# A change to a kernel

A Trainium2 kernel in raw Bass. Each change is traced through the code before it is run; then its result is given, and at the end why.

## The inputs

From the reference program:

~~~python
D_MODEL = 1024
BATCH = 1
SEQ = 256
DEPTH = 2
N_MIXERS = 2
N_RET_LAYERS = (DEPTH + 1) // 2
N_MLA_LAYERS = DEPTH // 2
MIX_WIDTH = D_MODEL
MEM_LEN = 256
MEM_HEADS = 4
MEM_HEAD_DIM = 64
MEM_WIDTH = MEM_HEADS * MEM_HEAD_DIM
TOK_WIDTH = MIX_WIDTH - MEM_WIDTH
RET_HEADS = 6
RET_DK = 128
RET_DV = TOK_WIDTH // RET_HEADS
RET_CHUNK = 128
RET_IN = 4 * TOK_WIDTH + MEM_WIDTH
MLA_HEADS = 6
MLA_NOPE = 64
MLA_ROPE = 32
MLA_DV = TOK_WIDTH // MLA_HEADS
MLA_Q_RANK = 256
MLA_KV_RANK = 128
MLA_IN = MLA_Q_RANK + MLA_KV_RANK + MLA_ROPE + MEM_WIDTH
MLA_SCALE = (MLA_NOPE + MLA_ROPE) ** -0.5
Q_BLOCK = 128
D_FF = 2816
FFN_RES_WEIGHT = 0.5
ROPE_THETA = 10000.0
NORM_EPS = 1e-6
MIX_WIDTH_2 = D_MODEL
ATTN_HEADS = 8
ATTN_HEAD_DIM = 64
ATTN_DIM = ATTN_HEADS * ATTN_HEAD_DIM
CONV_DIM = D_MODEL // 4
CONV_WIDTH = 3
POOL_WINDOWS = (2, 4, 8, 16)
N_POOL_GROUPS = len(POOL_WINDOWS)
POOL_DIM = D_MODEL // 4
POOL_GD = POOL_DIM // N_POOL_GROUPS
RMS_EPS = 1e-6
def setup_inputs(seed=0):
    out = dict(first_inputs(seed))
    for name, value in second_inputs(seed + 1).items():
        if name != "x":
            out[name + "_2"] = value
    return out
def setup_inputs(seed=0):
    import zlib
    import numpy as np
    out = dict(_drawn_inputs(seed))
    spreads = {}
    factors = {'mem_norm': 6.028,
     'ret_head_norm': 7.554,
     'mla_q_norm': 4.536,
     'mla_kv_norm': 3.075,
     'pool_scale_2': 3.431}
    for name, (base, spread) in spreads.items():
        noise = np.random.default_rng([zlib.crc32(name.encode()), seed]).standard_normal(out[name].shape)
        drawn = base * np.exp(spread * noise) if base else spread * noise
        out[name] = __import__('jax').numpy.asarray(drawn.astype(out[name].dtype))
    for name, factor in factors.items():
        out[name] = (out[name] * factor).astype(out[name].dtype)
    return out
~~~

## The kernel

This version passes the check below. Parts that the changes do not touch are left out, as marked.

~~~python
import math
from contextlib import ExitStack
import numpy as np
import concourse.bass as bass
from concourse import mybir
P = 128
S = 256
T = S // P
D = 1024
KD = D // P
FF = 2816
SLOT = 2048
SC = SLOT // KD
RING = 3
CHUNKS = FF // SC
EPS = 1e-6
HEADS_R, HEADS_M, NOPE, ROPE, DV = 6, 6, 64, 32, 128
QR, KVR = 256, 128
QKW = NOPE + ROPE
MH, MD = 4, 64
# ... lines 21 to 24 left out
N_MEM, N_FFN, N_RET, N_MLA, N_STICK, N_WO = 4, 3 * CHUNKS, 13, 5, 10, 4
# ... lines 26 to 42 left out
WO_ORDER = {"ret": (0, 1, 3, 2), "mla": (3, 0, 1, 2), "stick": (0, 3, 2, 1)}
# ... lines 44 to 70 left out
def build(nc, ins, out):
# ... lines 72 to 74 left out
    with ctx:
        sb = lambda name, shape, dt=f32: ctx.enter_context(nc.sbuf_tensor(name, shape, dt))
        ps = lambda name, n: ctx.enter_context(nc.psum_tensor(name, [P, n], f32))
        sem = lambda name: ctx.enter_context(nc.semaphore(name))
        raw = sb("raw", [P, RING, SLOT])
        w_hi = sb("w_hi", [P, RING, SLOT], f32r)
        w_lo = sb("w_lo", [P, RING, SLOT], f32r)
# ... lines 82 to 85 left out
        m_hi = sb("m_hi", [P, KD, S], f32r)
        m_lo = sb("m_lo", [P, KD, S], f32r)
# ... lines 88 to 92 left out
        stat = sb("stat", [P, 32])
# ... lines 94 to 106 left out
        ident = cst("ident")
# ... lines 108 to 110 left out
            def take(self, *shape):
                n = int(np.prod(shape))
                v = big[:, self.at:self.at + n]
                self.at += n
                assert self.at <= BIG
                if len(shape) == 2:
                    v = v.rearrange("p (a b) -> p a b", a=shape[0])
                if len(shape) == 3:
                    v = v.rearrange("p (a b c) -> p a b c", a=shape[0], b=shape[1])
                return v
# ... lines 121 to 141 left out
        c_nat = am.take(T, QR + KVR)
        kr = am.take(T, ROPE)
# ... lines 144 to 155 left out
        pool_a, pool_b, pool_c, pool_e = (as_.take(2, S) for _ in range(4))
        small = sb("small", [P, 2, 8])
        pool_w = sb("pool_w", [P, 2, P])
        c_gain = sb("c_gain", [P, QR + KVR])
# ... lines 160 to 169 left out
        gate_banks = ps("gate_banks", 1024)
        bank0, bank1 = up_banks[:, 0:512], up_banks[:, 512:1024]
        bank6, bank7 = gate_banks[:, 0:512], gate_banks[:, 512:1024]
# ... lines 173 to 179 left out
        early = (mid[0:2], mid[2:4], [bank6, bank7])
        late = tuple([b[:, :] for b in pair] for pair in ((bank0, bank1), (bank6, bank7), (bank6, bank7)))
        raw_in = [sem(f"raw_in{r}") for r in range(RING)]
        hi_ready, lo_ready = sem("hi_ready"), sem("lo_ready")
        slot_done, first_half = sem("slot_done"), sem("first_half")
# ... lines 185 to 188 left out
        square, update = sem("square"), sem("update")
# ... lines 190 to 196 left out
        const_in, x_in, small_in = sem("const_in"), sem("x_in"), sem("small_in")
# ... lines 198 to 204 left out
        evac = sem("evac")
# ... lines 206 to 212 left out
        c_ss, c_rs, c_xn = sem("c_ss"), sem("c_rs"), sem("c_xn")
        c_turned, c_hi_done, c_lo_done = sem("c_turned"), sem("c_hi_done"), sem("c_lo_done")
# ... lines 215 to 219 left out
        pool_d, pool_mm, pool_hi, pool_lo = sem("pool_d"), sem("pool_mm"), sem("pool_hi"), sem("pool_lo")
# ... lines 221 to 225 left out
        for kind in SUBLAYERS:
# ... lines 227 to 361 left out
        SMALL_FIRST = 7 * 16
        SMALL_STICK = 8 * 16
        @block.tensor
        def _(pe):
            mm, tr = nc.tensor.matmul, nc.tensor.transpose
            def take(n, at=None):
                pe.wait_ge(lo_ready, (n if at is None else at) + 1)
# ... lines 369 to 482 left out
            def down_of(n, k0, t, hi, lo, first, end, halves=range(2)):
                r, ts = n % RING, slice(t * P, (t + 1) * P)
                for j in range(2):
                    for part, (a, w) in enumerate(((hi, w_hi), (hi, w_lo), (lo, w_hi))):
                        for c in halves:
                            last = mm(down[t][:, c * 512:(c + 1) * 512], a[:, k0 + j, ts],
                                      w[:, r, j * D + c * 512:j * D + (c + 1) * 512],
                                      start=(first and j == 0 and part == 0), stop=(end and j == 1 and part == 2))
                return last
            def gemm_down(n, k0, first, at=None, second=lambda: None):
                take(n, at)
                for t in range(T):
                    if t == T - 1:
                        second()
                    last = down_of(n, k0, t, m_hi, m_lo, first, False)
                last.then_inc(slot_done, 1)
# ... lines 499 to 547 left out
            def soft_step(heads, i, banks=early):
                if i < len(heads):
                    scores(heads[i], banks)
                if 0 <= i - 2 < len(heads):
                    prob_turn(heads[i - 2], banks)
                if 0 <= i - 3 < len(heads):
                    head_out(heads[i - 3], banks)
# ... lines 555 to 589 left out
            evacs = [0]
# ... lines 591 to 603 left out
            cols_of(2, next_bank(), m_hi, m_lo).then_inc(slot_done, 1)
# ... lines 605 to 608 left out
            cols_of(3, bank, m_hi, m_lo, tiles=(1,)).then_inc(slot_done, 1)
            pe.wait_ge(evac, evacs[0] - 1)
            ffns, sticks = 0, 0
            for u, kind in enumerate(SUBLAYERS):
                b = first_slot[u]
                if kind == "ffn":
                    e, g0, g1 = CHUNKS * ffns, (CHUNKS - 1) * ffns, (CHUNKS - 2) * ffns
                    first_slots(u + 1, b, gemm_bank, second=lambda: pe.wait_ge(evac, evacs[0]))
# ... lines 617 to 645 left out
                if kind == "ret":
# ... lines 647 to 649 left out
                    for j in range(2, N_RET):
# ... lines 651 to 654 left out
                        for half in range(2):
# ... lines 656 to 659 left out
                            if half == 1:
                                last.then_inc(slot_done, 1)
                            at = (j, half)
                            if at == (4, 0):
                                pe.wait_ge(evac, N_MEM + 4)
                            if at in SOFT_AT:
                                soft_step(mem, SOFT_AT[at])
# ... lines 667 to 671 left out
                    b += N_RET
                elif kind == "mla":
                    first_slots(u + 1, b, [next_bank() for t in range(T)])
                    gemm_cols(b + 2, next_bank())
                    mem = list(mem_heads(1, MH))
# ... lines 677 to 692 stand in the diff
                        for c in range(2):
# ... lines 694 to 699 stand in the diff
                        t, c = i // 3, i % 3
                        pe.wait_ge(*((uq_out, i + 1) if i < 2 else (ukv_out, i - 1)))
                        last = gemm_rows_into(b + 4, gemm_bank[i % 2][:, 0:third], t, (2,), 3 * third, c * third, third, c_hi, c_lo)
                        last.then_inc(ukv_mm if i < 5 else slot_done, 1)
                        if i == 1:
                            pe.wait_ge(uq_out, 4)
                        if i % 2 == 1:
                            soft_step(mem, 3 + i // 2)
# ... lines 708 to 732 left out
                else:
                    c0 = 4 * sticks
                    def pair_logits(s):
                        wait(pe, s_min, c0 + s - 1)
# ... lines 737 to 743 left out
                    def pair_sums(s):
                        pe.wait_ge(s_lk, c0 + s + 1)
                        if c0 + s == 0:
                            pe.wait_ge(const_in, 16)
                        tri, ones = cst("tri"), cst("ones")
                        for g in range(2):
                            lk, z = z_lk[:, g, :], mid[2 * (s % 2) + g]
                            mm(z[:, 0:S], tri, lk[:, 0:S], start=False, stop=True, skip_group_check=True)
                            mm(z[:, P:S], ones, lk[:, S:CAUSAL], start=False, stop=True, skip_group_check=True)
                            last = mm(z[:, S:CAUSAL], tri, lk[:, S:CAUSAL], start=False, stop=True, skip_group_check=True)
                        last.then_inc(s_cs, 1)
                    def pair_out(s):
                        pe.wait_ge(s_exp, c0 + s + 1)
                        wait(pe, s_lo, c0 + s - 1)
# ... lines 758 to 768 left out
                    def half_slot(j, tile, bank):
# ... lines 770 to 772 left out
                        if tile == 1:
                            last.then_inc(slot_done, 1)
                    bank = next_bank()
                    half_slot(4, 0, bank)
                    pe.wait_ge(evac, evacs[0] - 1)
# ... lines 778 to 780 left out
                    pair_sums(0)
# ... lines 782 to 786 left out
                    pair_sums(1)
                    pe.wait_ge(evac, evacs[0] - 1)
                    pair_logits(2)
                    half_slot(7, 1, bank)
                    pair_out(1)
                    gemm_cols(b + 8, next_bank())
                    pair_sums(2)
# ... lines 794 to 820 stand in the diff
                def stick_ready(i):
                    s, count = ((pool_lo, 2 * sticks), (conv_lo, sticks), (s_lo, 4 * sticks))[i]
                    pe.wait_ge(s, count)
                def mla_ready(i):
                    pe.wait_ge(a_lo, 2 * MH + 2 * (i + 1))
                ready = {"ret": wo_ready, "stick": stick_ready, "mla": mla_ready}[kind]
                ready(0)
                gemm_down(b + 1, 2 * WO_ORDER[kind][1], False, second=second_of_next)
                if kind == "mla":
                    soft_step(main, 7, late)
                    soft_step(main, 8, late)
                down_tail(b + 2, [2 * k for k in WO_ORDER[kind][2:]], u + 2, lambda i: ready(i + 1))
        @block.scalar
        def _(sc):
            act_fn = nc.scalar.activation
            link = linker(sc, act_link)
            def square_sum(src, dst, s, scale, bias):
                junk_free()
                act_fn(junk[:, 0:src.shape[1]], src, ACT.Square, scale=scale, accum_out=dst).then_inc(square, 1)
                squares[0] += 1
                junk_free()
                act_fn(dst, dst, ACT.Copy, bias=bias).then_inc(s, 1)
# ... lines 843 to 848 left out
            def high(n, at=None, base=None, width=SLOT):
                m = n if at is None else at
                if at is None:
                    sc.wait_ge(raw_in[n % RING], 16 * (n // RING + 1))
                    wait(sc, slot_done, n - RING + 1)
                else:
                    i, n0 = base
                    sc.wait_ge(raw_in[n0 % RING], i * 16 + 16 * (n0 // RING + 1))
                    sc.wait_ge(slot_done, m - RING + 1)
                r = n % RING
                act_fn(w_hi[:, r, 0:width], raw[:, r, 0:width], ACT.Copy).then_inc(hi_ready, 1)
# ... lines 860 to 874 left out
            def pre_high_half(p, t, c):
                dst = m_hi if p == 0 else h_hi
                sc.wait_ge(turned, 4 * p + 2 * t + c + 1)
                act_fn(dst[:, 4 * c:4 * c + 4, t * P:(t + 1) * P],
                       (bank6, bank7)[c][:, :].rearrange("p (k t) -> p k t", k=4), ACT.Copy).then_inc(h_hi_done, 1)
# ... lines 880 to 882 left out
            def first_high(c):
                sc.wait_ge((w0_half_in, raw_in[0])[c], 16)
                h = slice(c * SLOT // 2, (c + 1) * SLOT // 2)
                act_fn(w_hi[:, 0, h], raw[:, 0, h], ACT.Copy).then_inc((w0_half_hi, hi_ready)[c], 1)
            def post_half(u, t, c):
                if (t, c) == (T - 1, 1):
                    sc.wait_ge(slot_done, first_slot[u] + SLOTS_OF[SUBLAYERS[u]])
                else:
                    sc.wait_ge(down_done, 3 * u + 2 * t + c + 1)
                half = 1.0 if u % 3 == 1 else 0.5
# ... lines 893 to 897 left out
                if c == 0:
                    act_fn(parts[0], parts[0], ACT.Copy, bias=EPS / half ** 2).then_inc(square, 1)
# ... lines 900 to 920 left out
            evacs = [0]
            def copy_out(n, dst, func=ACT.Copy, scale=1.0, width=SC):
                sc.wait_ge(slot_done, n + 1)
                src = gemm_bank[evacs[0] % 2][:, :].rearrange("p (a b) -> p a b", a=2)[:, :, 0:width]
                act_fn(dst, src, func, scale=scale).then_inc(evac, 1)
                evacs[0] += 1
            def first_out(t, n, p, dsts):
                sc.wait_ge(*((first_half, p + 1) if t == 0 else (slot_done, n + 2)))
                if p:
                    sc.wait_ge(pre_rs, 2 * p + t + 1)
                bank = gemm_bank[evacs[0] % 2]
                for dst, s, c0, c1 in dsts:
                    at = side_of(n, s) * SC
                    last = act_fn(dst, bank[:, at + c0:at + c1], ACT.Copy, scale=scale_of(t) if p else 1.0)
                last.then_inc(evac, 1)
                evacs[0] += 1
            def rows_out(n, u, dsts, func=ACT.Copy):
                sc.wait_ge(slot_done, n + 1)
# ... lines 939 to 943 left out
                last.then_inc(evac, 1)
                evacs[0] += 1
            def head_high(head, banks=early):
                a, _, parts, k = head
                sc.wait_ge(a_out, a + 1)
                act_fn(m_hi[parts, k, :], banks[2][a % 2][parts, 0:S], ACT.Copy).then_inc(a_hi, 1)
            def head_exp(head, banks=early):
# ... lines 951 to 953 left out
                for t in range(T):
                    act_fn(prob[:, a % 2, t * S:(t + 1) * S], banks[0][a % 2][:, t * S:(t + 1) * S], ACT.Exp, bias=sm[:, a % 2, t, 1:2],
                           scale=scale_of(t) if scale is None else scale, accum_out=sm[:, a % 2, t, 2:3]).then_inc(a_exp, 1)
            def prob_copy(head, banks=early):
                a = head[0]
                sc.wait_ge(a_turned, a + 1)
                wait(sc, a_out, a - 1)
                act_fn(prob_T[:, a % 2, :], banks[1][a % 2], ACT.Copy).then_inc(a_probT, 1)
# ... lines 962 to 970 stand in the diff
            for t in range(T):
                pre_sum(0, t)
            for c in range(2):
# ... lines 974 to 978 left out
            for n in range(N_MEM):
                if n == 3:
                    pre_high(1, 0)
                if n < 2:
                    first_out(n, 0, 0, [(mv[:, s, n, :], s, 0, SC) for s in range(2)])
# ... lines 984 to 994 left out
            ffns, sticks = 0, 0
            for u, kind in enumerate(SUBLAYERS):
                b = first_slot[u]
                if kind == "ffn":
                    e, g0, g1 = CHUNKS * ffns, (CHUNKS - 1) * ffns, (CHUNKS - 2) * ffns
                    def side(parts, dst, s, n):
                        sc.wait_ge(slot_done, n)
# ... lines 1002 to 1005 left out
                    def act_high(i, k0=0):
                        sc.wait_ge(prod_done, e + 1 + i)
                        act_fn(m_hi[:, k0:k0 + 2, :], act.rearrange("p (a b) -> p a b", a=2), ACT.Copy).then_inc(act_hi_done, 1)
                    wait(sc, prod_done, e)
                    at = side_of(b, 0) * SC
                    for t in range(T):
                        sc.wait_ge(*((first_half, u + 2) if t == 0 else (slot_done, b + 2)))
# ... lines 1013 to 1019 left out
                    act_fn(m_hi[:, 2:4, :], turn_bank.rearrange("p (a b) -> p a b", a=2), ACT.Copy).then_inc(act_hi_done, 1)
# ... lines 1021 to 1047 left out
                else:
                    if kind == "ret":
# ... lines 1050 to 1064 left out
                        for j in range(N_RET):
                            steps((j, 0))
                            if 4 <= j < 10:
                                sc.wait_ge(slot_done, b + j + 1)
# ... lines 1069 to 1071 left out
                                act_fn(rope_sw[64:P, :], bank[0:64, :], ACT.Copy).then_inc(evac, 1)
                                evacs[0] += 1
                            elif j < 2:
                                first_out(j, b, u + 1, [(r_v[:, j, s * SC:(s + 1) * SC], s, 0, SC) for s in range(2)])
                                if j == 1:
                                    row_copy()
                            elif j < 3:
                                rows_out(b + j, u, [(r_v[:, :, j * SC:(j + 1) * SC], 0, SC)])
                            elif j == 3:
# ... lines 1081 to 1084 left out
                                sc.wait_ge(expo_ready, HEADS_R)
                                for h in (2 * j - 2, 2 * j - 1):
                                    act_fn(decay[:, h, :], decay[:, h, :], ACT.Exp).then_inc(decay_ready, 1)
                            steps((j, 1))
# ... lines 1089 to 1105 stand in the diff
                        soft_step(mem, 0)
                        soft_step(mem, 1)
                        half = HEADS_M * QKW // 2
                        sc.wait_ge(slot_done, b + 4)
                        for t in range(T):
                            for c in range(2):
                                act_fn(q_nat[:, t, c * half:(c + 1) * half], uq_banks[2 * t + c][:, 0:half], ACT.Copy).then_inc(uq_out, 1)
                        high(b + 5)
                        third = HEADS_M * (NOPE + DV) // 3
                        def kv_out(i):
# ... lines 1116 to 1118 left out
                            else:
                                sc.wait_ge(slot_done, b + 5)
                            act_fn(kv_nat[:, t, c * third:(c + 1) * third], gemm_bank[i % 2][:, 0:third], ACT.Copy).then_inc(ukv_out, 1)
                        def qk_copy(i):
                            sc.wait_ge(qk_turned, i + 1)
                            dst = (mq_T if i < 3 else mk2_T)[0:QKW, 2 * (i % 3):2 * (i % 3) + 2, :]
                            act_fn(dst, qk_banks[i][0:QKW, :].rearrange("p (a b) -> p a b", a=2), ACT.Copy).then_inc(qk_T, 1)
                        for i in range(6):
                            if i % 2 == 0:
                                soft_step(mem, 2 + i // 2)
                            kv_out(i)
                        soft_step(mem, 5)
                        for i in range(3):
                            qk_copy(i)
                        soft_step(mem, 6)
                        soft_step(mem, 7)
                        for i in range(3, 6):
                            qk_copy(i)
# ... lines 1137 to 1143 stand in the diff
                        b += N_MLA
                    else:
                        c0 = 4 * sticks
                        for j in range(2):
                            first_out(j, b, u + 1, [(s_v[:, j, s * SC:(s + 1) * SC], s, 0, SC) for s in range(2)])
# ... lines 1149 to 1153 left out
                        evacs[0] += N_STICK - 2
                        def pair_exp(s):
                            sc.wait_ge(s_min, c0 + s + 1)
                            wait(sc, s_out, c0 + s)
                            act_fn(z_a, z_abs, ACT.Exp).then_inc(s_exp, 1)
                        def pair_high(s):
                            sc.wait_ge(s_out, c0 + s + 1)
                            act_fn(m_hi[:, s, :], (bank6, bank7)[s % 2][:, 0:S], ACT.Copy).then_inc(s_hi, 1)
                        def pair_log(s):
                            sc.wait_ge(s_z, c0 + s + 1)
                            z = down[s % 2][:, :].rearrange("p (a b) -> p a b", a=2)[:, :, 0:CAUSAL]
                            if s:
                                sc.wait_ge(s_exp, c0 + s)
                            act_fn(z_abs, z, ACT.Abs).then_inc(s_abs, 1)
                            sc.wait_ge(s_abs, 3 * (c0 + s) + 1)
                            act_fn(z_abs, z_abs, ACT.Exp, scale=-1.0).then_inc(s_abs, 1)
                            sc.wait_ge(s_abs, 3 * (c0 + s) + 2)
                            wait(sc, s_lk, c0 + s)
# ... lines 1172 to 1189 left out
                        sc.wait_ge(small_in, SMALL_FIRST + SMALL_STICK * (sticks + 1))
                        sc.wait_ge(pool_mm, sticks + 1)
                        for j in range(2):
                            act_fn(m_hi[:, 6 + j, :], bank0[:, j * S:(j + 1) * S], ACT.Copy, scale=small[:, j, 3:4]).then_inc(pool_hi, 1)
                        sc.wait_ge(conv_done, 2 * (sticks + 1))
                        act_fn(m_hi[:, 4:6, :], conv_y, ACT.Copy).then_inc(conv_hi, 1)
                        pair_high(3)
                        sticks += 1
                        b += N_STICK
                    if kind != "mla":
                        high(b + 3)
                    if kind == "ret":
# ... lines 1202 to 1204 left out
        def _(ve):
            v = nc.vector
            link = linker(ve, dve_link)
            def low(n, at=None, width=SLOT):
# ... lines 1209 to 1214 stand in the diff
                r, h, q = n % RING, slice(SLOT // 2, 3 * SLOT // 4), slice(3 * SLOT // 4, SLOT)
                v.tensor_tensor(w_lo[:, r, h], raw[:, r, h], w_hi[:, r, h].bitcast(f32), ALU.subtract).then_inc(low_mid, 1)
                v.tensor_tensor(w_lo[:, r, q], raw[:, r, q], w_hi[:, r, q].bitcast(f32), ALU.subtract).then_inc(lo_ready, 1)
            def pre_scale(p, t):
# ... lines 1219 to 1223 left out
                for c in range(2):
                    h = slice(c * 512, (c + 1) * 512)
# ... lines 1226 to 1237 left out
            def pre_low(p, t):
                hi, lo = (m_hi, m_lo) if p == 0 else (h_hi, h_lo)
                for c in range(2):
                    ve.wait_ge(h_hi_done, 4 * p + 2 * t + c + 1)
                    sl = (slice(None), slice(4 * c, 4 * c + 4), slice(t * P, (t + 1) * P))
                    v.tensor_tensor(lo[sl], (bank6, bank7)[c][:, :].rearrange("p (k t) -> p k t", k=4),
                                    hi[sl].bitcast(f32), ALU.subtract).then_inc(h_lo_done, 1)
# ... lines 1245 to 1251 left out
            def post_add(u, t):
                ve.wait_ge(post_rs, 2 * u + t + 1)
                for c in range(2):
                    h = slice(c * 512, (c + 1) * 512)
                    ve.wait_ge(update, 4 * u + 2 * t + c + 1)
                    v.scalar_tensor_tensor(x[:, t, h], upd[:, h], stat[:, 12 + t:13 + t], x[:, t, h], ALU.mult, ALU.add).then_inc(x_new, 1)
# ... lines 1258 to 1280 left out
            def head_low(head, banks=early):
                a, _, parts, k = head
                ve.wait_ge(a_hi, a + 1)
                v.tensor_tensor(m_lo[parts, k, :], banks[2][a % 2][parts, 0:S], m_hi[parts, k, :].bitcast(f32),
                                ALU.subtract).then_inc(a_lo, 1)
# ... lines 1286 to 1303 left out
            def soft_step(heads, i, banks=early):
                if 0 <= i - 4 < len(heads):
                    head_low(heads[i - 4], banks)
                if i < len(heads):
                    head_max(heads[i], banks)
                if 0 <= i - 1 < len(heads):
                    head_norm(heads[i - 1])
# ... lines 1311 to 1355 left out
            ffns, sticks = 0, 0
            for u, kind in enumerate(SUBLAYERS):
# ... lines 1358 to 1429 left out
                else:
                    if kind == "ret":
# ... lines 1432 to 1454 left out
                        def pair_low(p):
                            ve.wait_ge(m_hi_done, p + 1)
                            v.tensor_tensor(m_lo[:, 2 * p:2 * p + 2, :], (bank6, bank7)[p % 2][:, :].rearrange("p (k t) -> p k t", k=2),
                                            m_hi[:, 2 * p:2 * p + 2, :].bitcast(f32), ALU.subtract).then_inc(m_lo_done, 1)
# ... lines 1459 to 1476 left out
                        for j in range(N_RET):
# ... lines 1478 to 1487 left out
                            low(b + j + 2)
                            if 4 <= j < 10:
                                ve.wait_ge(slot_done, b + j + 1)
# ... lines 1491 to 1493 left out
                                ve.wait_ge(evac, N_MEM + j + 1)
# ... lines 1495 to 1497 left out
                            steps((j, 1))
                        pair_low(1)
                        low(b + 15)
# ... lines 1501 to 1507 stand in the diff
                            at = S + 16 * t
                            c = trig[:, 0:1, at:at + 16].broadcast_to([P, heads, 16])
                            s = trig[:, 1:2, at:at + 16].broadcast_to([P, heads, 16])
                            v.tensor_tensor(tmp[0], x1, c, ALU.mult)
                            v.tensor_tensor(tmp[1], x2, s, ALU.mult)
                            v.tensor_tensor(tmp[2], x1, s, ALU.mult)
# ... lines 1514 to 1528 stand in the diff
                        ve.wait_ge(c_hi_done, 2)
                        v.tensor_tensor(c_lo[:, 2, :], bank7[:, 0:S], c_hi[:, 2, :].bitcast(f32), ALU.subtract).then_inc(c_lo_done, 1)
                        mem = mem_heads(MH)
                        main = [(2 * MH + h, QKW ** -0.5, slice(0, P), h) for h in range(HEADS_M)]
                        soft_step(mem, 0)
                        soft_step(mem, 1)
                        for t in range(T):
                            ve.wait_ge(uq_out, 2 * t + 2)
                            q = q_nat[:, t, :].rearrange("p (h d) -> p h d", h=HEADS_M)
                            rotate(q[:, :, NOPE:NOPE + 16], q[:, :, NOPE + 16:QKW], t, HEADS_M)
                            if t == 0:
                                soft_step(mem, 2)
                        v.tensor_copy(k_nat[:, 0, 0:1], q_nat[:, 0, 0:1]).then_inc(qk_ready, 1)
                        soft_step(mem, 3)
                        low(b + 5)
                        soft_step(mem, 4)
                        soft_step(mem, 5)
                        ve.wait_ge(ukv_out, 6)
                        ve.wait_ge(qk_ready, 1)
                        for t in range(T):
                            k = k_nat[:, t, :].rearrange("p (h d) -> p h d", h=HEADS_M)
                            kv = kv_nat[:, t, :].rearrange("p (h d) -> p h d", h=HEADS_M)
                            v.tensor_copy(k[:, :, 0:NOPE], kv[:, :, 0:NOPE])
                            last = v.tensor_copy(k[:, :, NOPE:QKW], kr[:, t:t + 1, :].broadcast_to([P, HEADS_M, ROPE]))
                        last.then_inc(qk_ready, 1)
                        soft_step(mem, 6)
# ... lines 1555 to 1563 stand in the diff
                        b += N_MLA
                    else:
                        c0 = 4 * sticks
                        outs = 4 + N_RET + 3 + N_STICK * sticks
                        places = (None, None, s_q[:, 0:2, :], s_k[:, 0:2, :], pool_p,
                                  s_q[:, 2:4, :], s_k[:, 2:4, :], gate_b, gate_c, conv_h)
                        def slot_out(j):
                            ve.wait_ge(slot_done, b + j + 1)
                            ve.wait_ge(evac, outs + j)
# ... lines 1573 to 1575 left out
                            v.scalar_tensor_tensor(places[j], src, AD ** -0.5 if j in (2, 5) else 1.0,
                                                   row_scale[:, :].unsqueeze(1).broadcast_to([P, 2, S]), ALU.mult, ALU.mult).then_inc(evac, 1)
# ... lines 1578 to 1583 left out
                        def pair_min(s):
                            ve.wait_ge(s_cs, c0 + s + 1)
# ... lines 1586 to 1589 left out
                        def pair_low(s):
                            ve.wait_ge(s_hi, c0 + s + 1)
                            v.tensor_tensor(m_lo[:, s, :], (bank6, bank7)[s % 2][:, 0:S], m_hi[:, s, :].bitcast(f32), ALU.subtract).then_inc(s_lo, 1)
                        def pair_keep(s):
                            ve.wait_ge(s_abs, 3 * (c0 + s) + 3)
# ... lines 1595 to 1628 left out
                        ve.wait_ge(evac, 4 + N_RET + 3 + 10 * (sticks + 1))
                        ve.wait_ge(small_in, SMALL_FIRST + SMALL_STICK * (sticks + 1))
# ... lines 1631 to 1634 left out
                        ve.wait_ge(pool_hi, 2 * (sticks + 1))
                        for j in range(2):
                            v.scalar_tensor_tensor(m_lo[:, 6 + j, :], bank0[:, j * S:(j + 1) * S], small[:, j, 3:4],
                                                   m_hi[:, 6 + j, :].bitcast(f32), ALU.mult, ALU.subtract).then_inc(pool_lo, 1)
# ... lines 1639 to 1650 left out
        def _(gp):
            g = nc.gpsimd
            link = linker(gp, pool_link)
            half = minus_half
            def pre_root(p, t):
                gp.wait_ge(pre_ss, 2 * p + t + 1)
                g.tensor_tensor(stat[:, 4 + t:5 + t], stat[:, t:t + 1], half[:, 0:1], ALU.pow).then_inc(pre_rs, 1)
            def post_root(u, t):
                gp.wait_ge(post_ss, 2 * u + t + 1)
                g.tensor_tensor(stat[:, 12 + t:13 + t], stat[:, 8 + t:9 + t], half[:, 0:1], ALU.pow).then_inc(post_rs, 1)
            def load_gain(buf, s, src):
                gp.dma_start(buf[:, :], src.partition_broadcast(P)).then_inc(s, 16)
            def low_first_half(u):
                n = first_slot[u + 1] + 1
                gp.wait_ge(hi_ready, n + 1)
                gp.wait_ge(slot_done, n - RING + 1)
                r, h = n % RING, slice(0, SLOT // 2)
                g.tensor_tensor(w_lo[:, r, h], raw[:, r, h], w_hi[:, r, h].bitcast(f32), ALU.subtract).then_inc(low_begun, 1)
# ... lines 1669 to 1671 left out
            def load_pre_gain(p):
                wait(gp, pre_xn, 4 * p)
                load_gain(pre_gain, pre_in, gain_row(p - 1, 0))
            def load_post_gain(u):
                wait(gp, x_new, 4 * u)
                load_gain(post_gain, post_in, gain_row(u, 1))
            load_gain(post_gain, pre_in, ins["mem_norm"])
            g.memset(half[:, :], -0.5).then_inc(half_set, 1)
            gp.wait_ge(half_set, 1)
            for t in range(T):
                pre_root(0, t)
            gp.wait_ge(w0_half_hi, 1)
            h = slice(0, SLOT // 2)
            g.tensor_tensor(w_lo[:, 0, h], raw[:, 0, h], w_hi[:, 0, h].bitcast(f32), ALU.subtract).then_inc(w0_half_lo, 1)
            gp.wait_ge(pre_in, 16)
# ... lines 1687 to 1689 left out
            gp.wait_ge(const_in, 16)
            gp.wait_ge(small_in, SMALL_FIRST)
            for h in range(HEADS_R):
# ... lines 1693 to 1697 left out
                gp.wait_ge(expo_ready, h + 1)
            g.memset(pool_w[:, :, :], 0.0).then_inc(pool_w_zero, 1)
            gp.wait_ge(pre_xn, 4)
            load_post_gain(0)
            load_pre_gain(2)
            gp.wait_ge(trig_ready, 2)
            g.tensor_scalar(trig[:, 1, 0:S], trig[:, 1, 0:S], cst("sign"), None, ALU.mult).then_inc(table_ready, 1)
            sticks = 0
            for u, kind in enumerate(SUBLAYERS):
                if kind == "ret":
                    for j in range(6):
                        gp.wait_ge(rope_swapped, j + 1)
                        gp.wait_ge(evac, N_MEM + 4 + j + 1)
                        gp.wait_ge(trig_scaled, 1)
                        link(g.tensor_tensor(rope_sw[:, :].rearrange("p (a b) -> p a b", a=2), rope_sw[:, :].rearrange("p (a b) -> p a b", a=2),
                                             trig[:, 1:2, 0:S].broadcast_to([P, 2, S]), ALU.mult))
                        gp.wait_ge(rope_cos, j + 1)
# ... lines 1715 to 1717 left out
                    for p in range(3):
                        gp.wait_ge(evac, N_MEM + 11 + p)
                        c = slice(p * SC, (p + 1) * SC)
                        for t in range(T):
                            last = g.tensor_tensor(r_g[:, t, c], r_g[:, t, c], hgain[:, c], ALU.mult)
                        last.then_inc(g_scaled, 1)
                        gp.wait_ge(r_var, p + 1)
# ... lines 1725 to 1732 stand in the diff
                    sums = [pool_p, pool_a, pool_b, pool_a, pool_b]
                    for i, w in enumerate(WINDOWS):
                        src, dst, sh = sums[i], sums[i + 1], w // 2
                        g.tensor_copy(dst[:, :, 0:sh], src[:, :, 0:sh])
                        link(g.tensor_tensor(dst[:, :, sh:S], src[:, :, sh:S], src[:, :, 0:S - sh], ALU.add))
                        o = slice(64 * (i % 2), 64 * (i % 2) + 64)
                        link(g.tensor_copy(pool_c[o, i // 2, :], dst[o, i // 2, :]))
                    link(g.tensor_tensor(pool_c, pool_c, cst("poolrc").rearrange("p (a b) -> p a b", a=2), ALU.mult))
                    g.tensor_tensor(pool_e, pool_c, pool_p, ALU.subtract).then_inc(pool_d, 1)
                    sticks += 1
# ... lines 1743 to 1767 left out
~~~

## The check

Each version is built for the chip and then run in the instruction-level simulator with its race detector on. The run must end, and the outputs must be finite and agree with the reference within bounds. A version can fail by a data race, a semaphore race, a deadlock, NaN or inf, wrong values, a read of memory that it has not written, or a refusal by the build. The simulator fills memory that was never written with NaN and refuses most reads of bytes that still belong to an earlier tile.

## Change 1, to the kernel above

~~~diff
--- before.py
+++ after.py
@@ -677,16 +677,18 @@
                     main = [(2 * MH + h, mq_T[0:QKW, h, :], mk2_T[0:QKW, h, :],
                              lambda kt, h=h: kv_nat[:, kt, h * (NOPE + DV) + NOPE:(h + 1) * (NOPE + DV)], (0, P))
                             for h in range(HEADS_M)]
-                    pe.wait_ge(c_xn, 2)
-                    for t in range(T):
-                        for k in range(3):
-                            bank, kk = (bank6, k) if k < 2 else (bank7, 0)
-                            last = tr(bank[:, kk * S + t * P:kk * S + (t + 1) * P], c_nat[:, t, k * P:(k + 1) * P], ident)
-                    last.then_inc(c_turned, 1)
+                    for bank, ks in ((bank6, (0, 1)), (bank7, (2,))):
+                        for t in range(T):
+                            if bank is bank6:
+                                pe.wait_ge(c_xn, t + 1)
+                            for k in ks:
+                                kk = k % 2
+                                last = tr(bank[:, kk * S + t * P:kk * S + (t + 1) * P], c_nat[:, t, k * P:(k + 1) * P], ident)
+                        last.then_inc(c_turned, 1)
                     pe.wait_ge(evac, evacs[0])
                     soft_step(mem, 0)
                     soft_step(mem, 1)
-                    pe.wait_ge(c_lo_done, 2)
+                    pe.wait_ge(c_lo_done, 1)
                     take(b + 3)
                     half = HEADS_M * QKW // 2
                     for t in range(T):
@@ -694,6 +696,7 @@
                             last = gemm_rows_into(b + 3, uq_banks[2 * t + c][:, 0:half], t, range(2), 2 * half, c * half, half, c_hi, c_lo)
                     last.then_inc(slot_done, 1)
                     soft_step(mem, 2)
+                    pe.wait_ge(c_lo_done, 2)
                     take(b + 4)
                     third = HEADS_M * (NOPE + DV) // 3
                     for i in range(6):
@@ -794,27 +797,30 @@
                     pair_logits(3)
                     gemm_cols(b + 9, next_bank())
                     pair_out(2)
-                    pair_sums(3)
-                    pe.wait_ge(evac, evacs[0])
-                    pe.wait_ge(pool_d, sticks + 1)
-                    pe.wait_ge(small_in, SMALL_FIRST + SMALL_STICK * (sticks + 1))
-                    for j in range(2):
-                        last = mm(bank0[:, j * S:(j + 1) * S], pool_w[:, j, :], pool_e[:, j, :], start=True, stop=True)
-                    last.then_inc(pool_mm, 1)
                     pe.wait_ge(s_lo, c0 + 2)
                     sticks += 1
                     b += N_STICK
                 def second():
                     if kind == "stick":
+                        pair_sums(3)
+                        pe.wait_ge(evac, evacs[0])
+                        pe.wait_ge(pool_d, sticks)
+                        pe.wait_ge(small_in, SMALL_FIRST + SMALL_STICK * sticks)
+                        for j in range(2):
+                            last = mm(bank0[:, j * S:(j + 1) * S], pool_w[:, j, :], pool_e[:, j, :], start=True, stop=True)
+                        last.then_inc(pool_mm, 1)
                         pe.wait_ge(s_min, 4 * sticks)
-                    elif kind == "mla":
-                        soft_step(main, 2, late)
-                gemm_down(b, 2 * WO_ORDER[kind][0], True, second=second)
+                if kind == "mla":
+                    take(b)
+                    for i, (t, c) in enumerate(((0, 0), (0, 1), (1, 0), (1, 1))):
+                        last = down_of(b, 2 * WO_ORDER[kind][0], t, m_hi, m_lo, True, False, (c,))
+                        if i == 3:
+                            last.then_inc(slot_done, 1)
+                        soft_step(main, 2 + i, late)
+                else:
+                    gemm_down(b, 2 * WO_ORDER[kind][0], True, second=second)
                 if kind == "stick":
                     pair_out(3)
-                if kind == "mla":
-                    for i in range(3, 6):
-                        soft_step(main, i, late)
                 def second_of_next():
                     if kind == "mla":
                         soft_step(main, 6, late)
@@ -962,9 +968,11 @@
             def soft_step(heads, i, banks=early):
                 if 0 <= i - 4 < len(heads):
                     head_high(heads[i - 4], banks)
+                if banks is late and 0 <= i - 2 < len(heads):
+                    prob_copy(heads[i - 2], banks)
                 if i < len(heads):
                     head_exp(heads[i], banks)
-                if 0 <= i - 2 < len(heads):
+                if banks is early and 0 <= i - 2 < len(heads):
                     prob_copy(heads[i - 2], banks)
             def mem_heads(a0):
                 return [(a0 + h, None, slice(64 * (h % 2), 64 * (h % 2) + 64), 6 + h // 2) for h in range(MH)]
@@ -1089,17 +1097,20 @@
                             high(b + j + 3)
                         b += N_RET
                     elif kind == "mla":
+                        def squares_of(t):
+                            sc.wait_ge(evac, evacs[0])
+                            square_sum(c_nat[:, t, 0:QR], stat[:, 16 + 2 * t:17 + 2 * t], c_ss, QR ** -0.5, EPS)
+                            square_sum(c_nat[:, t, QR:QR + KVR], stat[:, 17 + 2 * t:18 + 2 * t], c_ss, KVR ** -0.5, EPS)
                         first_out(0, b, u + 1, [(c_nat[:, 0, 0:QR], 0, 0, QR), (c_nat[:, 0, QR:QR + KVR], 1, 0, KVR), (kr[:, 0, :], 1, KVR, KVR + ROPE)])
+                        squares_of(0)
+                        first_out(1, b, u + 1, [(c_nat[:, 1, 0:QR], 0, 0, QR), (c_nat[:, 1, QR:QR + KVR], 1, 0, KVR), (kr[:, 1, :], 1, KVR, KVR + ROPE)])
+                        squares_of(1)
                         high(b + 3, width=2 * HEADS_M * QKW)
-                        first_out(1, b, u + 1, [(c_nat[:, 1, 0:QR], 0, 0, QR), (c_nat[:, 1, QR:QR + KVR], 1, 0, KVR), (kr[:, 1, :], 1, KVR, KVR + ROPE)])
-                        sc.wait_ge(evac, evacs[0])
-                        for t in range(T):
-                            square_sum(c_nat[:, t, 0:QR], stat[:, 16 + t:17 + t], c_ss, QR ** -0.5, EPS)
-                            square_sum(c_nat[:, t, QR:QR + KVR], stat[:, 18 + t:19 + t], c_ss, KVR ** -0.5, EPS)
                         high(b + 4, width=HEADS_M * (NOPE + DV))
                         copy_out(b + 2, qm_T, scale=MD ** -0.5)
                         sc.wait_ge(c_turned, 1)
                         act_fn(c_hi[:, 0:2, :], bank6[:, :].rearrange("p (a b) -> p a b", a=2), ACT.Copy).then_inc(c_hi_done, 1)
+                        sc.wait_ge(c_turned, 2)
                         act_fn(c_hi[:, 2, :], bank7[:, 0:S], ACT.Copy).then_inc(c_hi_done, 1)
                         mem = mem_heads(MH)
                         main = [(2 * MH + h, QKW ** -0.5, slice(0, P), h) for h in range(HEADS_M)]
@@ -1137,7 +1148,7 @@
                         high(b + 6)
                         for i in range(len(main) + 4):
                             soft_step(main, i, late)
-                            if i == 1:
+                            if i == 5:
                                 high(b + 7)
                             if i == 6:
                                 high(b + 8)
@@ -1209,6 +1220,10 @@
                 ve.wait_ge(hi_ready, (n if at is None else at) + 1)
                 r = n % RING
                 v.tensor_tensor(w_lo[:, r, 0:width], raw[:, r, 0:width], w_hi[:, r, 0:width].bitcast(f32), ALU.subtract).then_inc(lo_ready, 1)
+            def low_of(n, c0, c1):
+                ve.wait_ge(hi_ready, n + 1)
+                r, h = n % RING, slice(c0, c1)
+                return v.tensor_tensor(w_lo[:, r, h], raw[:, r, h], w_hi[:, r, h].bitcast(f32), ALU.subtract)
             def low_second_half(n):
                 ve.wait_ge(hi_ready, n + 1)
                 ve.wait_ge(low_begun, U_OF[n])
@@ -1501,7 +1516,6 @@
                         gate_pair(2)
                         b += N_RET
                     elif kind == "mla":
-                        low(b + 3, width=2 * HEADS_M * QKW)
                         def rotate(x1, x2, t, heads):
                             n = heads * 16
                             tmp = [rt[:, j, 0:n].rearrange("p (a b) -> p a b", a=heads) for j in range(4)]
@@ -1514,15 +1528,15 @@
                             link(v.tensor_tensor(tmp[3], x2, c, ALU.mult))
                             v.tensor_tensor(x1, tmp[0], tmp[1], ALU.subtract)
                             link(v.tensor_tensor(x2, tmp[2], tmp[3], ALU.add))
-                        ve.wait_ge(evac, N_MEM + N_RET + 2)
                         for t in range(T):
+                            ve.wait_ge(evac, N_MEM + N_RET + 1 + t)
                             rotate(kr[:, t:t + 1, 0:16], kr[:, t:t + 1, 16:32], t, 1)
-                        ve.wait_ge(c_rs, 1)
-                        for t in range(T):
-                            v.scalar_tensor_tensor(c_nat[:, t, 0:QR], c_nat[:, t, 0:QR], stat[:, 24 + t:25 + t], c_gain[:, 0:QR], ALU.mult, ALU.mult)
-                            last = v.scalar_tensor_tensor(c_nat[:, t, QR:QR + KVR], c_nat[:, t, QR:QR + KVR], stat[:, 26 + t:27 + t],
+                            ve.wait_ge(c_rs, t + 1)
+                            v.scalar_tensor_tensor(c_nat[:, t, 0:QR], c_nat[:, t, 0:QR], stat[:, 24 + 2 * t:25 + 2 * t], c_gain[:, 0:QR], ALU.mult, ALU.mult)
+                            last = v.scalar_tensor_tensor(c_nat[:, t, QR:QR + KVR], c_nat[:, t, QR:QR + KVR], stat[:, 25 + 2 * t:26 + 2 * t],
                                                           c_gain[:, QR:QR + KVR], ALU.mult, ALU.mult)
                             last.then_inc(c_xn, 1)
+                        low(b + 3, width=2 * HEADS_M * QKW)
                         low(b + 4, width=HEADS_M * (NOPE + DV))
                         ve.wait_ge(c_hi_done, 1)
                         v.tensor_tensor(c_lo[:, 0:2, :], bank6[:, :].rearrange("p (a b) -> p a b", a=2), c_hi[:, 0:2, :].bitcast(f32), ALU.subtract).then_inc(c_lo_done, 1)
@@ -1555,9 +1569,11 @@
                         soft_step(mem, 7)
                         for i in range(len(main) + 4):
                             soft_step(main, i, late)
-                            if i == 1:
-                                low(b + 6)
-                            if i == 2:
+                            if i == 3:
+                                low_of(b + 6, 0, SLOT // 2)
+                            if i == 4:
+                                low_of(b + 6, SLOT // 2, SLOT).then_inc(lo_ready, 1)
+                            if i == 6:
                                 low(b + 7)
                             if i == 7:
                                 low(b + 8)
@@ -1725,8 +1741,9 @@
                         r = r_rs[:, 4 * p:4 * p + 4]
                         g.tensor_tensor(r, r, half[:, 0:4], ALU.pow).then_inc(r_rs_ready, 1)
                 elif kind == "mla":
-                    gp.wait_ge(c_ss, 4)
-                    g.tensor_tensor(stat[:, 24:28], stat[:, 16:20], half[:, 0:4], ALU.pow).then_inc(c_rs, 1)
+                    for t in range(T):
+                        gp.wait_ge(c_ss, 2 * t + 2)
+                        g.tensor_tensor(stat[:, 24 + 2 * t:26 + 2 * t], stat[:, 16 + 2 * t:18 + 2 * t], half[:, 0:2], ALU.pow).then_inc(c_rs, 1)
                 elif kind == "stick":
                     gp.wait_ge(evac, 4 + N_RET + 3 + 10 * sticks + 5)
                     wait(gp, pool_mm, sticks)
~~~

### Trace

1. Hunks in order.
 - PE mla: `c_nat` transposes regrouped by bank, with `c_xn` waits of 1 and 2 and two `c_turned` increments. The wait before `take(b + 3)` falls to `c_lo_done` 1, and `c_lo_done` 2 now stands before `take(b + 4)`.
 - PE stick: `pair_sums(3)` and the pool matmul into bank0 move into `second()`.
 - PE Wo: mla runs four `down_of` pieces with `soft_step(main, 2..5, late)` between them.
 - Scalar: late `prob_copy` goes before `head_exp`; squares are taken per tile; `stat` columns are re-paired; a `c_turned` 2 wait is added; `high(b + 7)` moves to i == 5.
 - Vector: `low_of` is added; `low(b + 3)` moves later; norm runs per tile; the lows in the late loop move.
 - Pool: two `pow` operations, one per tile.

2. Statistics layout. For t=0, `stat` 16 and 17 are written, Pool turns 16:18 into 24:26 after `c_ss` 2, and Vector reads 24 and 25 after `c_rs` 1. For t=1 the columns are 18, 19, then 26:28, then 26 and 27, after `c_ss` 4 and `c_rs` 2. Scalar raises `c_ss` in that same tile order. Vector's `evac` waits are 4+13+1 and 4+13+2, the two `first_out` increments. Every column has its writer.

3. Does moving `low(b + 3)` behind the norm form a cycle? Scalar does both squares, then `high(b + 3)`, which needs only slot b done. The norm needs squares and Pool. PE's transposes need `c_xn`, not `lo_ready`. `take(b + 3)` comes after them. No cycle.

4. Transposes. For bank6, t=0 and 1 with k=0,1 fill columns 0:128, 256:384, then 128:256, 384:512, and `c_turned` becomes 1. For bank7, k=2 gives kk=0 and columns 0:256, and `c_turned` becomes 2. Scalar copies bank6 after 1 and bank7 after 2; `c_hi_done` reaches 1, then 2. Vector subtracts bank6 (`c_lo_done` 1), then bank7 (`c_lo_done` 2). Scalar reading bank6 while PE writes bank7 touches two different banks.

5. Stick. `second()` runs after `sticks += 1`, so `pool_d, sticks` equals the old `sticks + 1`; `c0` was fixed earlier. `pair_sums(3)` writes mid[2] and mid[3]. The t=0 half of the down product writes `down[0]`, the banks of pair 2; `pair_out(2)` waited `s_exp` c0+3, which follows `s_min` c0+3. Pair 3's banks are protected by `s_min` 4*sticks before t=1. Whether Vector's low for this slot stands before `pair_min(3)` lies in left-out lines; nothing printed shows a cycle.

6. Late softmax, scalar order. Step 4 is `head_high(0)`, `prob_copy(2)`, `head_exp(4)`. `prob_copy(2)` needs PE step 4's `prob_turn(2)`; its probabilities come from exp of head 2 and Vector's norm in step 3. `prob_turn(2)` reuses bank6 after head 0; `head_high(0)` still comes first in scalar step 4 and `head_low(0)` first in Vector step 4. `scores(4)` needs bank0 freed by exp 2, from scalar step 2. Step 9 has only `head_high(5)` left. No cycle.

7. Weight slots in mla, with B the layer base. PE finishes B+5 before step 5, takes B+6 after step 5, and takes B+7 after step 8. `low_of` completes B+6 after Vector step 4; B+7 follows step 6 and B+8 follows step 7. Scalar's `high(B+7)` needs slot B+4 and `high(B+8)` at i == 6 needs slot B+5; both are done by then. The two `low_of` pieces cover 0:1024 and 1024:2048, and the increment sits on the second. `ready(0)` needs heads 0 and 1 low, which is Vector step 5, fed by PE step 4. This closes.

8. The lowered wait: does `c_lo_done` 1 suffice for the b+3 product? Its operand reads use `range(2)`, so `c_hi[:, 0:2]` and `c_lo[:, 0:2]` are ready. Its outputs are `uq_banks[0..3]`, four banks, whose definition is among left-out lines. The printed waits constrain them. The b+4 product writes `gemm_bank[0]` and `[1]` after `uq_out` 1 and 2, so the first two are the gemm pair. `pe.wait_ge(uq_out, 4)` stands just before `soft_step(mem, 3)`, whose `head_out(0)` is the first use of `early[2]`, bank6.

9. Could the other two be in mid? `early` uses mid[0:2] for scores and mid[2:4] for turned probabilities. Scores of heads 0 and 1 are live there from steps 0 and 1, just before the uq product. `soft_step(mem, 2)` follows that product at once, with `scores(2)` into mid[0] and `prob_turn(0)` into mid[2] and no printed `uq_out` wait. Outside mid, bank0, bank1, bank6 and bank7 remain. So the four banks likely include bank7, most naturally as `uq_banks[3]`, written at t=1, c=1.

10. Who still reads bank7 then? Scalar's `c_hi[:, 2, :]` copy and Vector's `c_lo[:, 2, :]` subtraction, which completes with `c_lo_done` 2. PE has only `c_lo_done` 1, raised by the bank6 subtraction before it. Could another wait close this? `take(b + 3)` needs `low(b + 3)`, issued before either `c_lo` instruction. The `evac` wait concerns `copy_out(b + 2)`, before scalar's `c_hi` copies. `soft_step(mem, 0)` and `(mem, 1)` only issue scores on PE, and turns begin at step 2. The new `c_lo_done` 2 stands after the whole product.

11. The old code waited for 2 before the product, which covered both banks. Now PE's bank7 write and Vector's bank7 read have no printed edge. The Trainium skill's PSUM page says the hardware does not arbitrate accesses by two engines to one bank and quadrant, and raises a collision error. Beyond the conflict, the product's first matmul could overwrite the transposed `c_nat` k=2 block before it is subtracted.

12. Weighing. Slot ordering, statistics and late softmax close on printed lines. The remaining fault is the unprotected reuse of bank7 by the uq product; it rests on an inference about `uq_banks` that the surrounding waits support strongly. The missing edge exists on every schedule even if timing often hides it, and a race detector should report it first. A stick deadlock is a weaker possibility in unseen lines. The forecast is a data race.

Verdict before the run: it fails with a data race (chance of passing: 13 in 100).

### Result

The version failed with a data race.

~~~text
PsumBankConflict: PSUM bank conflict (core 0): PE WRITE(gate_banks) and the earlier Activation READ(gate_banks) both use PSUM bank 7, partitions 0-31, and nothing orders them: the earlier instruction is Activation instruction #417 and engine PE is only synchronized with Activation instructions through #416.
Prior Instruction I-7697 : ACT Activation wait:S[c_turned]>=2 out=[dt.float32r@h_both_set+1024:[[4096, 128], [1, 256]]] in=[dt.float32@gate_banks_set+512:[[1024, 128], [1, 256]], 0, 1, 0] func=ActivationFunctionType.Copy  update:S[c_hi_done]++1
Current Instruction I-3200 :  PE Matmult out=[dt.float32@gate_banks_set+512:[[1024, 128], [1, 288]]] in=[dt.float32r@w_hi_set+288:[[6144, 128], [1, 288]], dt.float32r@h_both_set+128:[[4096, 128], [1, 128]]] start_tensor_calc=True stop_tensor_calc=False tile_size=(128, 128) tile_position=(0, 0) 
~~~

## Trying a fix

Steps 9 to 11 found this: PE's I-3200, `w_hi` offset 288 and operand offset 128, is t=1, c=1 into bank 7; Activation #417 is the `c_hi[:, 2, :]` copy. Only that piece needs `c_lo_done` 2, so the lowered wait keeps its purpose for three.

~~~diff
--- before.py
+++ after.py
@@ -694,4 +694,6 @@
                     for t in range(T):
                         for c in range(2):
+                            if (t, c) == (T - 1, 1):
+                                pe.wait_ge(c_lo_done, 2)
                             last = gemm_rows_into(b + 3, uq_banks[2 * t + c][:, 0:half], t, range(2), 2 * half, c * half, half, c_hi, c_lo)
                     last.then_inc(slot_done, 1)
~~~

`c_lo_done` 2 follows Vector's bank 7 read, which itself waited for `c_hi_done` 2, so both readers precede PE's write; count 1 already covers bank 6. No cycle arises, since `c_turned` 2 comes before the product. The remaining risk is a second fault behind this one, above all a stick deadlock if Vector's left-out order puts `pair_min(3)` before the low that `take(b)` needs. A pass is more likely. Chance of passing: 77 in 100.

The patched version passed the check.

The passing run confirms that the wait before the t=1, c=1 piece closes the missing order, and that the feared stick deadlock, a guess at left-out lines, does not occur; no chip ran the patched version. The patch cures the fault. It gives up that piece's overlap with the bank7 subtraction and leaves the three others on count 1. The `c_lo_done` 2 before `take(b + 4)` is now redundant.

## Why change 1 failed

The deciding rule is from the Trainium skill's PSUM page: two engines in one bank and quadrant at once raise a collision, and colliding readers mostly get wrong data. Before the change, `pe.wait_ge(c_lo_done, 2)` ahead of the whole product protected these lines, because it followed both readers of both banks. A run on a chip could go wrong when the two accesses overlap in time, and an early write would replace data not yet read.

The trace in hindsight. The forecast was right, and step 10 decided it. Step 11 has one false phrase, "the product's first matmul could overwrite": the first matmul writes `uq_banks[0]`, and the bank7 write opens the t=1, c=1 piece. Step 3 says that `high(b + 3)` needs only slot b done; `high` also waits for `raw_in`, and the patched version, which keeps that order, ran through. Step 11 names the Vector read; the message reports the Activation read, which step 10 also listed. Steps 8 and 9 inferred `uq_banks` from surrounding waits because its definition is left out; the offset 512 in the message settles that `uq_banks[3]` is bank7. The possible stick deadlock in steps 5 and 12 rested on unseen lines; the patched version keeps that code and ran through.

To carry over. When a change splits one completion count over several PSUM banks and lowers a consumer's wait, check the banks the consumer writes as well as the operands it reads. Each such write must come, through one wait or a chain of them, after every earlier access by another engine to the same quadrants of that bank.
